# A change to a kernel

A Trainium2 kernel in raw Bass. Each change is traced through the code before it is run; then its result is given, and at the end why.

## The inputs

From the reference program:

~~~python
D_MODEL = 1024
BATCH = 1
SEQ = 512
DEPTH = 2
DEC_BATCH = 8
DEC_SEQ = 1
PAST_LEN = 2048
PAGE_SIZE = 128
MIX_HALF = D_MODEL // 2
SC_WIDTH = MIX_HALF
SC_K = 3
GLA_HEADS = 4
GLA_DV = MIX_HALF // GLA_HEADS
GLA_DK = GLA_DV // 2
GLA_RANK = 16
GLA_TAU = 16.0
GLA_CHUNK = 16
FOX_HEADS = 8
FOX_HD = MIX_HALF // FOX_HEADS
Q_BLOCK = 128
FOX_BIAS_LO = 3.0
FOX_BIAS_HI = 12.0
CF_WIDTH = MIX_HALF
CF_K = 31
D_FF = ((8 * D_MODEL + 3 * 256 - 1) // (3 * 256)) * 256
DN_ALPHA = (2 * DEPTH) ** 0.25
DN_BETA = (8 * DEPTH) ** -0.25
EPS = 1e-5
AB_SPLITS = (SC_WIDTH, SC_WIDTH, SC_WIDTH, GLA_HEADS * GLA_DK, GLA_HEADS * GLA_DK, GLA_HEADS * GLA_DV, GLA_HEADS * GLA_DV, GLA_RANK)
CD_SPLITS = (FOX_HEADS * FOX_HD, FOX_HEADS * FOX_HD, FOX_HEADS * FOX_HD, FOX_HEADS, CF_WIDTH, CF_WIDTH)
F32 = jnp.float32
kernel_name = 'hybrid_conv_gla_fox_conformer_step'
~~~

The reference program's inputs, by name, type and shape:

~~~text
x_prompt: float32 [1, 512, 1024]
x_sample: float32 [8, 1, 1024]
state_conv_a: float32 [8, 2, 512]
state_gla: float32 [8, 4, 64, 128]
cache_k: float32 [160, 128, 8, 64]
cache_v: float32 [160, 128, 8, 64]
cache_logf: float32 [160, 128, 8]
state_conv_d: float32 [8, 30, 512]
page_table: int32 [8, 16]
ab_w_in: float32 [1024, 3088]
ab_conv_w: float32 [3, 512]
gla_w_gate2: float32 [16, 256]
gla_b_gate: float32 [256]
gla_norm_g: float32 [128]
ab_w_out: float32 [1024, 1024]
cd_w_in: float32 [1024, 2568]
fox_b_f: float32 [8]
cf_conv_w: float32 [31, 512]
cf_conv_b: float32 [512]
cf_ln_g: float32 [512]
cf_ln_b: float32 [512]
cd_w_out: float32 [1024, 1024]
ffn_w_in: float32 [2, 1024, 5632]
ffn_w_out: float32 [2, 2816, 1024]
ln_g: float32 [2, 2, 1024]
ln_b: float32 [2, 2, 1024]
~~~

## The kernel

This version passes the check below. Parts that the changes do not touch are left out, as marked.

~~~python
from contextlib import ExitStack
import numpy as np
import concourse.bass as bass
from concourse import mybir
F32 = mybir.dt.float32
F32R = mybir.dt.float32r
BF16 = mybir.dt.bfloat16
I32 = mybir.dt.int32
ALU = mybir.AluOpType
ACT = mybir.ActivationFunctionType
AX = mybir.AxisListType.X
P = 128
D = 1024
KD = D // P
TP = 512
TS = 8
T = TP + TS
HT = T // 2
# ... lines 19 to 21 left out
PHYS = 160
DFF = 2816
KF = DFF // P
HALF_KF = KF // 2
# ... lines 26 to 33 stand in the diff
CLAMPED = "VectorE clamps the table to the cache's pages, and the sync engine waits for that"
GC = TP // P
LEVELS = 7
CF_TAPS = 31
# ... lines 38 to 40 left out
TILES_AB = 24
# ... lines 42 to 52 left out
PARAM_AT, _n = {}, 0
for _name, _w in _PARAMS:
    PARAM_AT[_name] = _n
    _n += _w
PARAM_COLS = _n
# ... lines 58 to 60 left out
def bass_hybrid_step(nc, A, O):
    with ExitStack() as ctx:
        base = (nc.sbuf_base + 31) // 32 * 32
        def at(name, shape, offset, dt=F32):
            return nc.alloc_sbuf_tensor_at(name, shape, dt, offset=base + offset)
        def sem(name):
            return ctx.enter_context(nc.semaphore(name))
        TB = T * 4
# ... lines 69 to 86 left out
        par = keep("par", [P, PARAM_COLS])
        con = keep("con", [P, CONST_COLS])
        mean = at("mean", [P, T], small[0])
# ... lines 90 to 103 left out
        small_c = keep("small_c", [P, 64])
# ... lines 105 to 109 left out
        eps_c = keep("eps_c", [P, 1])
# ... lines 111 to 114 left out
        ident = con[:, 0:128]
        ones = con[:, 128:256]
# ... lines 117 to 131 left out
        pj = at("pj", [P, TILES_AB, T], o_z)
        mh_ab = at("mh_ab", [P, KD, T], o_z, F32R)
        ml_ab = at("ml_ab", [P, KD, T], o_z + 16 * TB, F32R)
        o_g = o_z + TILES_AB * TB
        attn = at("attn", [P, GC * 4, P], o_g)
        vtok = at("vtok", [P, GC, 512], o_g + 8192)
        gla_o = at("gla_o", [P, 4, T], o_g + 24576)
        gla_s0 = at("gla_s0", [P, NB, 2, P], o_g + 24576 + 8320)
        assert 24576 + 8320 + 8192 + TILES_AB * TB <= zone
        kwtok = at("kwtok", [P, GC, 256], o_xs)
        gla_s = at("gla_s", [P, GC, 2, P], o_xs + 4096)
        sam_q = at("sam_q", [P, NB, 2, 32], o_g + 28672)
# ... lines 144 to 149 stand in the diff
        r_t = at("r_t", [P, T], o_g + 24576)
        gcum = at("gcum", [P, 2, TP], o_g + 24576)
        loga = at("loga", [P, 2, T], o_g + 28672)
# ... lines 153 to 157 left out
        upad_flat = at("upad_flat", [P, 4 * U_ROW + TS], o_z + CD_A * TB)
        upad = upad_flat[:, 0:4 * U_ROW].rearrange("p (t n) -> p t n", t=4)
        o_k = o_z + TILES_CD * TB + 384
        assert (4 * U_ROW + TS) * 4 <= 4 * TB + 384
# ... lines 162 to 190 left out
        ps = ctx.enter_context(nc.psum_tensor("ps", [P, 8, 512], F32))
# ... lines 192 to 209 left out
        ln_middle = sem("ln_middle")
        ln_squared = sem("ln_squared")
        ln_sum = sem("ln_sum")
        ln_centered = sem("ln_centered")
        ln_sq = sem("ln_sq")
        ln_var = sem("ln_var")
        ln_veps = sem("ln_veps")
# ... lines 217 to 223 stand in the diff
        cd_scaled, cd_done = sem("cd_scaled"), sem("cd_done")
        gate_ready = sem("gate_ready")
        half_done = sem("half_done")
# ... lines 227 to 241 left out
        kv_sum, state_c, o_sum, o_copied = (sem(n) for n in ("kv_sum", "state_c", "o_sum", "o_copied"))
        sam_decay, sam_decayed, vsam_turned, vsam_copied, vb_sum, vb_used, sam_state, sq_staged, sam_rows, sam_o = (
            sem(n) for n in ("sam_decay", "sam_decayed", "vsam_turned", "vsam_copied", "vb_sum", "vb_used", "sam_state", "sq_staged", "sam_rows", "sam_o"))
        rms_squared, token_sum, rms_std, root_ready, root_cast, g_silu, conv_y, y_ab = (
            sem(n) for n in ("rms_squared", "token_sum", "rms_std", "root_ready", "root_cast", "g_silu", "conv_y", "y_ab"))
# ... lines 247 to 266 left out
        PH = {}
        s0 = t0 = 0
        for name, slots, tiles in (("ab_in", 24, 24), ("ab_out", 8, 16), ("f0_in", 44, 44), ("f0_out", 16, 8),
                                   ("cd_in", 20, 20), ("cd_out", 8, 16), ("f1_in", 44, 44), ("f1_out", 16, 8)):
# ... lines 271 to 274 left out
        def halves(ap):
            return ap.rearrange("p (h n) -> p h n", h=2)
        @block.sync
        def _(sp):
# ... lines 279 to 281 left out
            def weight_slot(name, i, j, first=False):
                if not first:
                    sp.wait_ge(w_rest, PH[name][0] + 4 * i + j + 1 - RAW)
                src = A["w_" + name][bass.ds(4 * i + j, 1)].rearrange("o p n -> p (o n)")
                sp.dma_start(raw[:, j, 0:BLOCKS.get(name, KD) * P], src).then_inc(w_landed[j], 16)
            for h in range(2):
                sp.dma_start(raw[:, 0, 512 * h:512 * h + 512], A["w_ab_in"][0, :, 512 * h:512 * h + 512]).then_inc(w_first_in[h], 16)
                sp.dma_start(x[:, h:h + 1, :], A["xt"][:, h:h + 1, :]).then_inc(x_in[h], 16)
            sp.dma_start(x[:, 2:4, :], A["xt"][:, 2:4, :]).then_inc(x_in[2], 16)
            sp.dma_start(x[:, 4:6, :], A["xt"][:, 4:6, :]).then_inc(x_in[3], 16)
            sp.dma_start(x[:, 6:8, :], A["xt"][:, 6:8, :]).then_inc(x_in[4], 16)
            weight_slot("ab_in", 0, 1, first=True)
            sp.dma_start(par[:], A["params"]).then_inc(par_in, 16)
            sp.sem_inc(w_landed[0], 16)
            weight_slot("ab_in", 0, 2, first=True)
            weight_slot("ab_in", 0, 3, first=True)
            sp.dma_start(con[:], A["consts"]).then_inc(con_in, 16)
            sp.dma_start(imask[:], A["imask"]).then_inc(state_in, 16)
            sp.dma_start(table[:], A["table"]).then_inc(state_in, 16)
            sp.dma_start(conv_a_state[:], A["conv_a_state"]).then_inc(state_in, 16)
            sp.dma_start(gla_s0[:], A["gla_state"]).then_inc(state_in, 16)
# ... lines 303 to 306 left out
            sp.wait_ge(table_clamped, 1)
# ... lines 308 to 322 left out
            sp.dma_start(w_f[:], A["w_f"]).then_inc(par_in, 16)
# ... lines 324 to 327 left out
            def page_slot(cache, ids, count):
                sp.wait_ge(pages_free, count + 1)
# ... lines 330 to 351 left out
            sp.wait_ge(slot_used, SPLIT + PH["cd_in"][0] + TILES_CD)
            sp.dma_start(conv_state[:], A["conv_d_state"]).then_inc(state_in, 16)
            with sp.Fori(1, NB) as b:
# ... lines 355 to 357 left out
            weights("cd_out", 1)
            with sp.Fori(0, 11) as i:
                weights("f1_in", i)
# ... lines 361 to 370 stand in the diff
            sp.wait_ge(logf_sent, 16)
            sp.wait_ge(conv_sent, 16)
        @block.scalar
        def _(act):
# ... lines 375 to 379 left out
            def rounded(i4, n, j, b):
                act.wait_ge(w_landed[j], i4)
                act.wait_ge(slot_used, n + 1)
                nc.scalar.activation(wh[:, j % SPLIT, 0:b * P], raw[:, j, 0:b * P], ACT.Copy).then_inc(w_rounded, 1)
# ... lines 384 to 421 left out
            def split_rows(dst, src, k):
                nc.scalar.activation(dst[:, k, 0:T], src, ACT.Copy).then_inc(x_hi, 1)
            def scaled_and_rounded(name, idx, i, j):
                _, slots, t, tiles = PH[name]
                if (4 * i + j + 1) % (slots // tiles):
                    return
                m, at = (4 * i + j + 1) * tiles // slots - 1, PARAM_AT["ln_gb"] + 16 * LN_OF[idx]
# ... lines 429 to 444 left out
            def halves_before_ln(name, idx, inside=None):
                s, _, t, _ = PH[name]
# ... lines 447 to 467 left out
            def squares(idx, part):
                for k in range(4 * part, 4 * part + 4):
                    act.wait_ge(ln_centered, LN_BASE[idx] + k + 1)
                    nc.scalar.activation(sq[:, k, :], x[:, k, :], ACT.Square).then_inc(ln_sq, 1)
            def deviation(idx):
                act.wait_ge(ln_var, LN_OF[idx] + 1)
                nc.scalar.activation(halves(rstd[:]), ps[:, 4:6, 0:HT], ACT.Sqrt, bias=eps_c[:, 0:1], scale=1.0 / D)\
                    .then_inc(ln_std, 1)
            def scaled_row(idx, k):
                at = PARAM_AT["ln_gb"] + 16 * LN_OF[idx] + 2 * k
                act.wait_ge(ln_scaled, LN_BASE[idx] + k + 1)
                nc.scalar.activation(x[:, k, :], x[:, k, :], ACT.Identity, bias=par[:, at + 1:at + 2],
                                     scale=par[:, at:at + 1]).then_inc(ln_out, 1)
            def squares_of(idx):
                base = LN_BASE[idx]
# ... lines 483 to 489 left out
            def product_and_squares(name, idx):
                after_tile = squares_of(idx)
                product(name, lambda i, j: after_tile(2 * i + j // 2) if j % 2 == 1 else None, peeled=2)
# ... lines 493 to 504 stand in the diff
                    t = gate_0 if first else gate_t
                    at = 2 if first else 0
                    act.wait_ge(gate_scaled, m0 + m + 1)
                    nc.scalar.activation(t[:], t[:], ACT.Silu, bias=wgb[:, at, 1:2]).then_inc(gate_ready, 1)
                def hidden(m, first=False):
                    act.wait_ge(hid_ready, m0 + m + 2)
                    nc.scalar.activation(hh[:, bass.ds(m, 1), :].rearrange("p o n -> p (o n)"), (up_0 if first else hid_t)[:], ACT.Copy)\
# ... lines 512 to 552 left out
            nc.scalar.activation(wh[:, 1, 0:KD * P], raw[:, 1, 0:KD * P], ACT.Copy).then_inc(w_first_hi, 1)
# ... lines 554 to 556 left out
            nc.scalar.activation(causal_b[:], con[:, 904:1032], ACT.Copy).then_inc(setup, 1)
            act.wait_ge(setup, 2)
            def level_exps(levels):
                for l in levels:
                    act.wait_ge(lv_diff, l + 1)
                    nc.scalar.activation(gdiff[:, l % 2], gdiff[:, l % 2], ACT.Exp, scale=1.0 / 16.0).then_inc(lv_exp, 1)
            def linear_attention(i):
                if i == 0:
                    act.wait_ge(z_sum, 1)
                    for t in range(2):
                        last = nc.scalar.activation(halves(zpre[:, t, :]), ps[:, 4 + 2 * t:6 + 2 * t, 0:HT], ACT.Identity,
                                                    bias=par[:, PARAM_AT["b_gate"] + t:PARAM_AT["b_gate"] + t + 1])
# ... lines 569 to 571 left out
                    nc.scalar.activation(zexp[:], zexp[:], ACT.Ln, bias=1.0).then_inc(z_log, 1)
                elif i == 1:
# ... lines 574 to 578 left out
                    nc.scalar.activation(tiny[:].rearrange("p (a b) -> p a b", a=2), loga[:, :, TP:T], ACT.Exp,
                                         scale=1.0 / 16.0).then_inc(sam_decay, 1)
                    level_exps((0, 1))
                elif i == 2:
                    act.wait_ge(vsam_turned, 1)
                    nc.scalar.activation(vsam[:], ps[0:NB, 7, :], ACT.Copy).then_inc(vsam_copied, 1)
                elif i == 5:
                    for j in range(2):
                        act.wait_ge(acc_free[j], TILES_AB // 2 + 1)
                    nc.scalar.activation(pj[:, AB_G:AB_G + 4, :], pj[:, AB_G:AB_G + 4, :], ACT.Silu).then_inc(g_silu, 1)
            def exps_inside(i, j):
# ... lines 590 to 594 left out
                if (i, j) == (5, 0):
                    act.wait_ge(kw_diff, 1)
                    nc.scalar.activation(gdiff[:, 0], gdiff[:, 0], ACT.Exp, scale=1.0 / 16.0)
                    nc.scalar.activation(gdiff[:, 1], gcum[:], ACT.Exp, scale=1.0 / 16.0).then_inc(kw_exp, 1)
                    act.wait_ge(sam_rows, 1)
                    nc.scalar.activation(sam_copy[:], ps[:, 6, :], ACT.Copy).then_inc(sam_rows, 1)
                elif (i, j) == (5, 1):
# ... lines 602 to 608 left out
                    nc.scalar.activation(rms_sq[:, :, TP:T], gla_o[:, :, TP:T], ACT.Square).then_inc(rms_squared, 1)
                elif (i, j) == (5, 2):
                    act.wait_ge(conv_y, 1)
                    for k in range(4):
                        split_rows(mh_ab, pj[:, AB_HV + k, :], k)
            product("ab_in", inside=exps_inside, behind=linear_attention)
            act.wait_ge(kw_turned, 1)
            for c in range(GC):
                last = nc.scalar.activation(kwtok[:, c, :], ps[:, 6 + c // 2, 256 * (c % 2):256 * (c % 2) + 256], ACT.Copy)
            last.then_inc(kw_tok, 1)
            def outputs_of(two):
                act.wait_ge(o_sum, two + 1)
                for c in (2 * two, 2 * two + 1):
                    at_ = 256 * (c % 2)
                    last = nc.scalar.activation(gla_o[:, :, P * c:P * c + P].rearrange("p (a c) t -> p c a t", c=2),
                                                ps[:, 4 + 2 * two:6 + 2 * two, at_:at_ + 256].rearrange("p c (a t) -> p c a t", a=2), ACT.Copy)
                last.then_inc(o_copied, 1)
                act.wait_ge(o_copied, two + 1)
                cols = slice(256 * two, 256 * two + 256)
# ... lines 628 to 634 stand in the diff
                    outputs_of(0)
# ... lines 636 to 642 stand in the diff
                    deviations_of(1)
                    act.wait_ge(y_ab, 3)
                    for h in range(4):
# ... lines 646 to 649 left out
            def forget_logits(h):
                act.wait_ge(f_sum, 2 * h + 2)
                nc.scalar.activation(frow[0][:, HT * h:HT * h + HT], ps[:, 4, 0:HT], ACT.Identity,
                                     bias=par_of("b_f", 1)).then_inc(f_read, 1)
            def forget_parts(h):
                act.wait_ge(f_sum, 2 * h + 1)
                nc.scalar.activation(frow[1][:, HT * h:HT * h + HT], ps[:, 4, 0:HT], ACT.Copy).then_inc(f_read, 1)
            def forget_gates():
# ... lines 658 to 661 left out
                nc.scalar.activation(frow[3][:], frow[2][:], ACT.Exp, scale=-1.0).then_inc(f_log, 1)
            def shifted(i, j, done, func=ACT.Identity):
                act.wait_ge(cd_scaled, done + 1)
                dst = pj2[:, CD_GROUPS[i] + j, :]
                nc.scalar.activation(dst, dst, func, bias=wgb[:, 4 * i + j, 1:2]).then_inc(cd_done, 1)
            def gate_shifted(t):
                act.wait_ge(cd_scaled, 4 + t + 1)
                dst = pj2[:, CD_GATE + t, :]
                nc.scalar.activation(dst, dst, ACT.Sigmoid, bias=wgb[:, 4 + 2 * t, 1:2]).then_inc(cd_done, 1)
            def score_rows_of(part):
                act.wait_ge(pages_free, 16 * part + 20)
                act.wait_ge(kt_done, part)
                nc.scalar.activation(score_rows[:], ps[:, 5 + 2 * part, :], ACT.Copy).then_inc(ks_copied, 1)
# ... lines 675 to 686 left out
            def probabilities(n):
                w, b = P * (UNIT_TILES[n % 4] + 1), n % 2
                act.wait_ge(r_ready, n + 1)
                for h2 in range(2):
                    last = nc.scalar.activation(prob[:, b, h2, 0:w], prob[:, b, h2, 0:w], ACT.Copy,
                                                scale=tiny[:, 8 + 2 * b + h2:9 + 2 * b + h2])
# ... lines 693 to 743 left out
            def conv_out():
                g, b = par_of("cf_g", 4), par_of("cf_lb", 4)
                for k in range(4):
                    act.wait_ge(cv_scaled, k + 1)
                    nc.scalar.activation(pj2[:, CD_GATE + k, :], pj2[:, CD_GATE + k, :], ACT.Silu,
                                         bias=b[:, k:k + 1], scale=g[:, k:k + 1]).then_inc(cv_out, 1)
# ... lines 750 to 786 left out
        def _(pool):
# ... lines 788 to 833 left out
            def hidden(name):
                m0 = 0 if name == "f0_in" else 22
                def tile(i, j):
                    if j % 2 == 1:
# ... lines 838 to 840 left out
                        nc.gpsimd.tensor_tensor(hl[:, bass.ds(m, 1), :].rearrange("p o n -> p (o n)"), src[:],
                                                hh[:, bass.ds(m, 1), :].rearrange("p o n -> p (o n)").bitcast(F32),
                                                ALU.subtract).then_inc(hid_split, 1)
# ... lines 844 to 854 left out
            nc.gpsimd.memset(eps_c[:], EPS).then_inc(setup, 1)
            pool.sem_inc(hid_split, 1)
            for h in range(2):
                pool.wait_ge(w_first_hi, h + 1)
                nc.gpsimd.tensor_tensor(wl[:, 0, 512 * h:512 * h + 512], raw[:, 0, 512 * h:512 * h + 512],
                                        wh[:, 0, 512 * h:512 * h + 512].bitcast(F32), ALU.subtract).then_inc(w_first_lo, 1)
# ... lines 861 to 871 left out
            pool.dma_start(O["conv_a_p"], pj[:, AB_CG:AB_CG + 4, TP - 2:TP]).then_inc(out_sent, 16)
# ... lines 873 to 875 left out
            for j in range(4):
                next_rest("ab_out", 0, j, False)
                if j == 2:
                    pool.wait_ge(state_c, GC)
                    pool.dma_start(O["gla_p"], gla_s[:, GC - 1]).then_inc(out_sent, 16)
# ... lines 881 to 907 left out
            nc.gpsimd.tensor_tensor(pj2[:, U:U + 4, TP:T], prod_d[:, :, :, 0], par_of("cf_b", 4)[:, :, None].to_broadcast([P, 4, TS]),
# ... lines 909 to 916 left out
            pool.dma_start(O["conv_d_s"], conv_state_out[:]).then_inc(out_sent, 16)
            pool.wait_ge(logf_sent, 16)
            product("cd_out")
# ... lines 920 to 933 stand in the diff
            pe.sem_inc(pages_free, 4)
            def idle_products(count):
                for _ in range(count):
                    nc.tensor.matmul(ps[:, 7, 0:264], q_wide[:, 0, 0:P], q_wide[:].rearrange("p a n -> p (a n)")[:, 0:264], start=True, stop=True)
            pe.wait_ge(dve_own, 1)
            idle_products(5)
# ... lines 940 to 952 left out
            def product(name, split=None, idx=None, ln=None, rows=x_rows, order=range(KD), behind_tile=None, behind_body=None,
                        behind_slot=None, inside=None):
                s, slots, t, _ = PH[name]
                hi, lo = rows
                end = T if ln is None else TX
                def body(i, first_slots=False, behind=None):
                    for j in range(4):
# ... lines 960 to 978 left out
                        else:
                            pe.wait_ge(acc_free[j % 2], t // 2 + i * 2 + j // 2 + 1)
                            out = [ps[:, 2 * (j % 2) + h, 0:end - HT if h else HT] for h in range(2)]
                            for nth, k in enumerate(order):
                                if first_weights and k == 4:
                                    pe.wait_ge(w_first_lo, 2)
                                if first_slots and j == 0:
                                    if ln is not None and k == 0:
                                        pe.wait_ge(gb_split, LN_OF[ln] + 1)
# ... lines 988 to 1031 left out
            def product_halves(name, split, rows, first, behind=None):
                s, _, t, _ = PH[name]
# ... lines 1034 to 1077 left out
            def level_scores(l):
# ... lines 1079 to 1082 left out
                for u in range(GC * 4):
                    h2, hp, c = u % 2, u // 2 % 2, u // 4
                    r0, place = 64 * h2, 2 * c + hp
# ... lines 1086 to 1091 left out
            def diagonal_scores(part):
                pe.wait_ge(lv_kept, LEVELS - 1 + part)
                for u in range(8):
                    h2, hp, c = u % 2, u // 2 % 2, 2 * part + u // 4
                    r0, place = 64 * h2, 2 * (c % 2) + hp
# ... lines 1097 to 1130 left out
            def sample_values(part):
                pe.wait_ge(lv_kept, 2 + 2 * part)
                for b in range(4 * part, 4 * part + 4):
                    for h2 in range(2):
                        r0 = 64 * h2
# ... lines 1136 to 1139 left out
            def sample_rows():
# ... lines 1141 to 1143 left out
                for part in range(2):
                    for hp in range(2):
                        for g in range(4):
                            b, place = 4 * part + g, 2 * part + hp
# ... lines 1148 to 1170 left out
            def gate_rows():
                pe.wait_ge(par_in, 16)
                for h in range(2):
                    for two in range(2):
                        for g in range(4):
                            k = 4 * two + g
                            a = PARAM_AT["w_r"] + 32 * k
                            mm = nc.tensor.matmul(ps[32 * g:32 * g + 32, 4 + h, 0:HT], par[:, a:a + 32], x[:, k, HT * h:HT * h + HT],
                                                  start=two == 0, stop=two == 1)
                mm.then_inc(r_sum, 1)
            product("ab_in", split=0, behind_slot=gate_rows, behind_body=linear_attention, inside=attention_inside)
            def keys_turned():
                pe.wait_ge(kw_ready, 1)
                pe.wait_ge(lv_kept, LEVELS + 1)
                for c in range(GC):
                    for hp in range(2):
                        mm = nc.tensor.transpose(ps[:, 6 + c // 2, 256 * (c % 2) + P * hp:256 * (c % 2) + P * hp + P],
                                                 qk[0][:, hp, P * c:P * c + P], ident)
                mm.then_inc(kw_turned, 1)
            def chunk_states():
                pe.wait_ge(kw_tok, 1)
                pe.wait_ge(v_tok, 1)
# ... lines 1193 to 1203 stand in the diff
                        for h2 in range(2):
                            h = 2 * hp + h2
                            mm = nc.tensor.matmul(ps[:, 4 + 2 * two + h2, at_:at_ + P], vtok[:, c, P * h:P * h + P],
                                                  attn[:, 8 * h2 + 2 * c + hp, :], start=True, stop=c == 0)
                        for h2 in range(2):
                            r0 = 64 * h2
                            if c > 0:
                                mm = nc.tensor.matmul(ps[:, 4 + 2 * two + h2, at_:at_ + P], gla_s[r0:r0 + 64, c - 1, hp, :],
                                                      qk[1][r0:r0 + 64, hp, P * c:P * c + P], start=False, stop=True)
                mm.then_inc(o_sum, 1)
            def sums_of(two):
# ... lines 1215 to 1236 stand in the diff
                    keys_turned()
                elif m == 1:
                    chunk_states()
                elif m == 2:
# ... lines 1241 to 1253 left out
            def forget_logits(h):
                if h == 0:
                    pe.wait_ge(par_in, 32)
                    pe.wait_ge(ln_out, LN_BASE[1] + KD)
# ... lines 1258 to 1275 left out
            def scores(n):
# ... lines 1277 to 1284 left out
                for h2 in range(2):
                    r0 = 64 * h2
                    nc.tensor.matmul(ps[:, h2, 0:w], pj2[r0:r0 + 64, CD_Q + pair, P * tt:P * tt + P],
                                     pj2[r0:r0 + 64, CD_K + pair, 0:w], start=True, stop=False)
                for h2 in range(2):
                    r0 = 64 * h2 + 32 * (pair % 2)
# ... lines 1291 to 1295 left out
            def key_slots(i, j):
# ... lines 1297 to 1317 left out
                if (i, j) == (1, 1):
                    pe.wait_ge(later_in, 1)
                    pe.wait_ge(ln_centered, LN_BASE[1] + KD)
# ... lines 1321 to 1375 left out
            def outputs(n):
# ... lines 1377 to 1380 left out
                for c in range(tt + 1):
                    for h2 in range(2):
                        r0 = 64 * h2
# ... lines 1384 to 1450 left out
            def deviations_by_token():
                pe.wait_ge(ln_veps, 1)
                for c in range(5):
                    t = min(P * c, T - P)
                    mm = nc.tensor.matmul(ps[:, 4, c:c + 1], rstd[:, t:t + P], ident[:, 0:1], start=True, stop=True)
                mm.then_inc(token_sum, 1)
            def deviations_cast():
                pe.wait_ge(root_ready, 3)
                pe.wait_ge(acc_free[1], PH["f1_out"][2] // 2 + 3 + 2)
                for c, t, behind in ((0, 0, P), (1, P, 2 * P), (2, 2 * P, HT), (2, HT, 3 * P), (3, 3 * P, TP), (4, TP, T)):
                    row = t - min(P * c, T - P)
# ... lines 1462 to 1475 stand in the diff
            own = [0]
            V = nc.vector
            def link(ins):
# ... lines 1479 to 1485 left out
            def copy_tile(name, dst, m, j):
                dve.wait_ge(slot_used, m + (SPLIT + PH[name][0] + 1))
                V.tensor_copy(dst[:, bass.ds(m, 1), :].rearrange("p o (h n) -> p (o h) n", h=2), acc(j))\
                    .then_inc(acc_free[j % 2], 1)
            def copy_tiles(name, dst, first, behind):
                with dve.Fori(first // 2, behind // 2) as i:
                    for j in range(2):
                        copy_tile(name, dst, i * 2 + j, j)
            def residual_and_center(name, idx):
# ... lines 1495 to 1497 left out
                for m in range(tiles):
# ... lines 1499 to 1511 left out
                    if m >= 4:
                        first = done
                        while done < (3, 5, 7, 8)[m - 4]:
                            k = CENTERED[done]
                            V.scalar_tensor_tensor(out=halves(x[:, k, :]), in0=ps[:, 4:6, 0:HT], scalar=-1.0 / (P * GUESS),
                                                   in1=halves(x[:, k, :]), op0=ALU.mult, op1=ALU.add).then_inc(ln_centered, 1)
# ... lines 1518 to 1529 left out
            def residual(name, idx):
# ... lines 1531 to 1533 left out
                for m in range(tiles):
# ... lines 1535 to 1542 left out
                    if m == 0:
                        dve.wait_ge(gb_hi, LN_OF[idx] + 1)
                        V.tensor_tensor(xl[:, :, T:TX], par[:, at:at + 16].rearrange("p (k c) -> p k c", c=2),
                                        xh[:, :, T:TX].bitcast(F32), ALU.subtract).then_inc(gb_split, 1)
                    dve.wait_ge(x_hi, hi + m + 1)
                    V.scalar_tensor_tensor(out=xl[:, m, 0:T], in0=x[:, m, :], scalar=par[:, at + 2 * m:at + 2 * m + 1],
                                           in1=xh[:, m, 0:T].bitcast(F32), op0=ALU.mult, op1=ALU.subtract).then_inc(x_split, 1)
            def of_half(name, half, m):
                s, _, t, _ = PH[name]
# ... lines 1552 to 1560 left out
            def second_halves(name, idx):
                s, _, t, _ = PH[name]
                at = PARAM_AT["ln_gb"] + 16 * LN_OF[idx]
                hi = {0: 2, 1: 3, 3: 5}[idx] * KD
                for m in range(KD):
                    of_half(name, 1, m)
                    dve.wait_ge(acc_free[m % 2], (t + KD + m) // 2 + 1)
                    V.tensor_tensor(halves(x[:, m, :]), halves(x[:, m, :]), acc(m), ALU.add).then_inc(acc_free[m % 2], 1)
# ... lines 1569 to 1573 left out
                    if m == 0:
                        dve.wait_ge(gb_hi, LN_OF[idx] + 1)
                        V.tensor_tensor(xl[:, :, T:TX], par[:, at:at + 16].rearrange("p (k c) -> p k c", c=2),
                                        xh[:, :, T:TX].bitcast(F32), ALU.subtract).then_inc(gb_split, 1)
                    dve.wait_ge(x_hi, hi + m + 1)
                    V.scalar_tensor_tensor(out=xl[:, m, 0:T], in0=x[:, m, :], scalar=par[:, at + 2 * m:at + 2 * m + 1],
                                           in1=xh[:, m, 0:T].bitcast(F32), op0=ALU.mult, op1=ALU.subtract).then_inc(x_split, 1)
            def mean_of_rows(idx):
                dve.wait_ge(ln_sum, LN_OF[idx] + 1)
                link(V.tensor_scalar(halves(mean[:]), ps[:, 6:8, 0:HT], 1.0 / D, None, ALU.mult))
            def center(idx, ks):
                for k in ks:
                    V.scalar_tensor_tensor(out=halves(x[:, k, :]), in0=ps[:, 6:8, 0:HT], scalar=-1.0 / D,
                                           in1=halves(x[:, k, :]), op0=ALU.mult, op1=ALU.add).then_inc(ln_centered, 1)
            def add_squares(idx):
                dve.wait_ge(ln_sq, LN_BASE[idx] + KD)
                link(V.tensor_tensor(sq[:, 0:4, :], sq[:, 0:4, :], sq[:, 4:8, :], ALU.add))
                V.tensor_tensor(sq[:, 0:2, :], sq[:, 0:2, :], sq[:, 2:4, :], ALU.add).then_inc(ln_sq_added, 1)
            def inverse_deviation(idx):
                dve.wait_ge(ln_std, LN_OF[idx] + 1)
                link(V.reciprocal(rstd[:], rstd[:]))
            def scale_row(idx, k):
                V.tensor_tensor(x[:, k, :], x[:, k, :], rstd[:], ALU.mult).then_inc(ln_scaled, 1)
            def mean_taken(dst, j, at, copied, count):
                V.tensor_copy(wgb[:, at, :], ps[:, 2 * j + 1, HT:HT + 2]).then_inc(wgb_ready, 1)
                dve.wait_ge(wgb_ready, copied)
                V.scalar_tensor_tensor(out=halves(dst), in0=halves(mean[:]), scalar=wgb[:, at, 0:1], in1=acc(j),
                                       op0=ALU.mult, op1=ALU.subtract).then_inc(acc_free[j], 1)
                dve.wait_ge(acc_free[j], count)
            def scaled(dst):
                return V.scalar_tensor_tensor(out=dst, in0=dst, scalar=-1.0, in1=rstd[:], op0=ALU.mult, op1=ALU.mult)
            def normalise_last(idx):
                base = LN_BASE[idx]
                dve.wait_ge(ln_squared, 1)
# ... lines 1608 to 1630 stand in the diff
                    dve.wait_ge(x_hi, lo + k + 1)
                    V.tensor_tensor(xl[:, k, 0:T], src(k), xh[:, k, 0:T].bitcast(F32), ALU.subtract).then_inc(x_split, 1)
            def x_rows(k):
                return x[:, k, :]
            def hidden(name, idx):
                s, _, t, _ = PH[name]
# ... lines 1637 to 1688 left out
            link(V.memset(small_b[:], 0.0))
            rest_rows(x_rows, 0)
            copy_tiles("ab_in", pj, 0, 2)
# ... lines 1692 to 1697 stand in the diff
            link(V.scalar_tensor_tensor(out=loga[:], in0=zpre[:], scalar=0.0, in1=zexp[:], op0=ALU.min, op1=ALU.subtract))
            dve.sem_inc(log_a, 1)
# ... lines 1700 to 1706 stand in the diff
            dve.wait_ge(state_in, 64)
            V.tensor_scalar(table[:], table[:], 0, PHYS - 1, ALU.max, ALU.min).then_inc(table_clamped, 1)
            def level_diff(l):
# ... lines 1710 to 1712 left out
                mid = g[:, :, half - 1:half].to_broadcast([P, 2 * TP // (2 * half), half])
                V.tensor_tensor(d[:, :, half:], g[:, :, half:], mid, ALU.subtract)
                V.tensor_tensor(d[:, :, 0:half], mid, g[:, :, 0:half], ALU.subtract).then_inc(lv_diff, 1)
# ... lines 1716 to 1743 left out
            copy_tile("ab_in", pj, 8, 0)
# ... lines 1745 to 1766 left out
            def conv_gated():
                V.tensor_tensor(pj[:, Y:Y + 4, :], pj[:, Y:Y + 4, :], pj[:, AB_BG:AB_BG + 4, :], ALU.mult).then_inc(conv_y, 1)
                link(V.tensor_copy(conv_a_state[:, :, :, 0], conv_a_state[:, :, :, 1]))
                V.tensor_copy(conv_a_state[:, :, :, 1], pj[:, U:U + 4, TP:T]).then_inc(conv_a_ready, 1)
# ... lines 1771 to 1792 left out
            def kept_keys():
                dve.wait_ge(kw_exp, 1)
                V.tensor_tensor(qk[0][:], pj[:, AB_K:AB_K + 2, 0:TP], gdiff[:, 0], ALU.mult)
                V.tensor_tensor(qk[1][:], pj[:, AB_Q:AB_Q + 2, 0:TP], gdiff[:, 1], ALU.mult).then_inc(kw_ready, 1)
# ... lines 1797 to 1803 left out
            for i in range(2, 6):
                for j in range(4):
                    if 4 * i + j > 8:
                        copy_tile("ab_in", pj, 4 * i + j, j)
# ... lines 1808 to 1842 left out
                if i == 4:
                    dve.wait_ge(lv_qk, LEVELS)
                    V.tensor_tensor(gdiff[:, 0].rearrange("p t (n b) -> p (t n) b", b=P),
                                    g4[:, :, P - 1:P].to_broadcast([P, 8, P]), g4, ALU.subtract).then_inc(kw_diff, 1)
            for part in range(2):
                diagonal_keep(part)
            def chunk_state(c):
                dve.wait_ge(kv_sum, c + 1)
                if c > 0:
                    dve.wait_ge(state_c, c)
                for hp in range(2):
                    for h2 in range(2):
# ... lines 1855 to 1858 left out
                        else:
                            last = V.scalar_tensor_tensor(out=gla_s[r, c, hp, :], in0=gla_s[r, c - 1, hp, :],
                                                          scalar=gdiff[r, 1, hp, P * c + P - 1:P * c + P], in1=src,
                                                          op0=ALU.mult, op1=ALU.add)
                last.then_inc(state_c, 1)
            def tokens(two):
                return slice(TP, T) if two == 2 else slice(256 * two, 256 * two + 256)
            def gate_of(two):
                dve.wait_ge(rms_squared, 1 if two == 2 else two + 2)
                link(V.tensor_tensor(gla_o[:, :, tokens(two)], gla_o[:, :, tokens(two)], pj[:, AB_G:AB_G + 4, tokens(two)], ALU.mult))
            def sample_normed():
                dve.wait_ge(rms_std, 1)
                link(V.reciprocal(rms_sq[:, :, TP:T], rms_sq[:, :, TP:T]))
                V.scalar_tensor_tensor(out=gla_o[:, :, TP:T], in0=gla_o[:, :, TP:T], scalar=par_of("norm_g", 1),
# ... lines 1873 to 1879 stand in the diff
                V.scalar_tensor_tensor(out=rows, in0=rows, scalar=par_of("norm_g", 1),
                                       in1=ps[:, 4 + 2 * two:6 + 2 * two, :].rearrange("p k (h t) -> p (k h) t", h=2),
                                       op0=ALU.mult, op1=ALU.mult).then_inc(y_ab, 1)
            first_half("ab_out", 0)
            first_half("ab_out", 1)
            for c in range(GC):
# ... lines 1886 to 1900 left out
            for h in range(4):
                dve.wait_ge(x_hi, KD + 5 + h)
                V.tensor_tensor(ml_ab[:, 4 + h, :], gla_o[:, h, :], mh_ab[:, 4 + h, :].bitcast(F32), ALU.subtract).then_inc(x_split, 1)
# ... lines 1904 to 1915 left out
            def taken(m):
# ... lines 1917 to 1921 left out
                V.scalar_tensor_tensor(out=halves(tile_of(m)), in0=halves(mean[:]), scalar=wgb[:, m, 0:1], in1=acc(m),
                                       op0=ALU.mult, op1=ALU.subtract).then_inc(acc_free[m % 2], 1)
# ... lines 1924 to 1956 left out
            def stage_query(b):
# ... lines 1958 to 1962 left out
                at_ = 8 * (b % 4)
# ... lines 1964 to 2047 left out
            def stage_p(b):
# ... lines 2049 to 2052 left out
                at_ = 8 * (b % 4)
# ... lines 2054 to 2207 left out
LN_BASE = [0, 8, None, 16, 24]
LN_OF = [0, 1, None, 2, 3]
# ... lines 2210 to 2258 left out
def kernel(x_prompt, x_sample, state_conv_a, state_gla, cache_k, cache_v, cache_logf, state_conv_d, page_table,
# ... lines 2260 to 2282 left out
    par = np.zeros((P, PARAM_COLS), np.float32)
# ... lines 2284 to 2335 left out
~~~

## The check

Each version is built for the chip and then run in the instruction-level simulator with its race detector on. The run must end, and the outputs must be finite and agree with the reference within bounds. A version can fail by a data race, a semaphore race, a deadlock, NaN or inf, wrong values, a read of memory that it has not written, or a refusal by the build. The simulator fills memory that was never written with NaN and refuses most reads of bytes that still belong to an earlier tile.

## Change 1, to the kernel above

~~~diff
--- before.py
+++ after.py
@@ -26,8 +26,6 @@
 ALPHA = float(4 ** 0.25)
 EPS = 1e-5
 GUESS = 3
-POOL_CENTERED = (5, 6, 7)
-POOL_OUT = (2, 5)
 CENTERED = (3, 4, 0, 5, 1, 6, 2, 7)
 CENTERED_AT = {4: (0, 1, 2), 5: (3, 4), 6: (5, 6), 7: (7,)}
 NEG = -1e30
@@ -144,6 +142,7 @@
         sam_copy = at("sam_copy", [P, 512], o_g + 30720)
         gla_kv = at("gla_kv", [P, NB, 2, P], o_z + AB_V * TB)
         rms_sq = at("rms_sq", [P, 4, T], o_z + AB_Q * TB)
+        roots = at("roots", [P, 2, 256], o_g + 16384)
         gdiff = at("gdiff", [P, 2, 2, TP], o_g + 16384)
         zpre = at("zpre", [P, 2, T], o_g)
         zexp = at("zexp", [P, 2, T], o_g + 16384)
@@ -217,7 +216,6 @@
         ln_std = sem("ln_std")
         ln_scaled = sem("ln_scaled")
         ln_out = sem("ln_out")
-        ln_pool = sem("ln_pool")
         ln_sq_added = sem("ln_sq_added")
         gb_hi, gb_split = sem("gb_hi"), sem("gb_split")
         gate_scaled, up_scaled, wgb_ready = sem("gate_scaled"), sem("up_scaled"), sem("wgb_ready")
@@ -361,10 +359,7 @@
             with sp.Fori(0, 4) as i:
                 weights("f1_out", i)
             for first, behind in ((0, 2), (2, 4), (4, 6), (6, 7), (7, 8)):
-                by_pool = sum(k < behind for k in POOL_OUT)
-                sp.wait_ge(ln_out, 3 * KD + behind - by_pool)
-                if by_pool:
-                    sp.wait_ge(ln_pool, len(POOL_CENTERED) + by_pool)
+                sp.wait_ge(ln_out, 3 * KD + behind)
                 sp.dma_start(O["y"][:, first:behind, :], x[:, first:behind, :]).then_inc(y_sent, 16)
             sp.wait_ge(y_sent, 80)
             sp.wait_ge(out_sent, 16 * OUT_CD)
@@ -493,12 +488,10 @@
             def normalise_last(idx):
                 act.wait_ge(ln_sum, LN_OF[idx] + 1)
                 nc.scalar.activation(halves(rstd[:]), ps[:, 6:8, 0:HT], ACT.Square).then_inc(ln_squared, 1)
-                nc.scalar.activation(halves(mean[:]), ps[:, 6:8, 0:HT], ACT.Copy, scale=1.0 / D).then_inc(ln_squared, 1)
                 act.wait_ge(token_sum, 3)
                 nc.scalar.activation(small_c[:, 0:5], ps[:, 4, 0:5], ACT.Sqrt, bias=eps_c[:, 0:1], scale=1.0 / D).then_inc(ln_std, 1)
                 for k in range(KD):
-                    if k not in POOL_OUT:
-                        scaled_row(idx, k)
+                    scaled_row(idx, k)
             def gated(name, idx):
                 m0 = 0 if name == "f0_in" else 22
                 def gate(m, first=False):
@@ -628,7 +621,7 @@
                 nc.scalar.activation(rms_sq[:, :, cols], gla_o[:, :, cols], ACT.Square).then_inc(rms_squared, 1)
             def deviations_of(two):
                 act.wait_ge(token_sum, two + 1)
-                nc.scalar.activation(small_c[:, 8 * two:8 * two + 8], ps[:, 4 + 2 * two, 0:8], ACT.Sqrt, bias=eps_c[:, 0:1], scale=1.0 / P)\
+                nc.scalar.activation(roots[:, two, :], ps[:, 4 + 2 * two, 0:256], ACT.Sqrt, bias=eps_c[:, 0:1], scale=1.0 / P)\
                     .then_inc(rms_std, 1)
             def heads_beside(j):
                 if j == 0:
@@ -636,7 +629,7 @@
                 elif j == 1:
                     outputs_of(1)
                     act.wait_ge(token_sum, 1)
-                    nc.scalar.activation(rms_sq[:, :, TP:T], ps[:, 4, 32:32 + 4 * TS].rearrange("p (h b) -> p h b", h=4),
+                    nc.scalar.activation(rms_sq[:, :, TP:T], ps[:, 4, 256:256 + 4 * TS].rearrange("p (h b) -> p h b", h=4),
                                          ACT.Sqrt, bias=eps_c[:, 0:1], scale=1.0 / P).then_inc(rms_std, 1)
                     deviations_of(0)
                 elif j == 2:
@@ -920,14 +913,6 @@
             pool.wait_ge(out_sent, 16 * OUT_CD)
             product("f1_in", hidden("f1_in"))
             squares_added("f1_out", 4)
-            pool.wait_ge(ln_squared, 2)
-            for k in POOL_CENTERED:
-                nc.gpsimd.tensor_tensor(x[:, k, :], x[:, k, :], mean[:], ALU.subtract).then_inc(ln_pool, 1)
-            for k in POOL_OUT:
-                at_ = PARAM_AT["ln_gb"] + 16 * LN_OF[4] + 2 * k
-                pool.wait_ge(ln_scaled, LN_BASE[4] + k + 1)
-                nc.gpsimd.tensor_scalar(x[:, k, :], x[:, k, :], par[:, at_:at_ + 1], par[:, at_ + 1:at_ + 2], ALU.mult, ALU.add)\
-                    .then_inc(ln_pool, 1)
         @block.tensor
         def _(pe):
             pe.sem_inc(slot_used, SPLIT)
@@ -1193,11 +1178,13 @@
                 pe.wait_ge(lv_kept, LEVELS + 2)
                 for c in range(GC):
                     for hp in range(2):
-                        mm = nc.tensor.matmul(ps[:, 4 + c, 256 * hp:256 * hp + 256], kwtok[:, c, P * hp:P * hp + P],
-                                              vtok[:, c, 256 * hp:256 * hp + 256], start=True, stop=True)
+                        for h2 in range(2):
+                            r0, at_ = 64 * h2, 256 * hp + P * h2
+                            mm = nc.tensor.matmul(ps[r0:r0 + 64, 4 + c, at_:at_ + P], kwtok[:, c, P * hp + r0:P * hp + r0 + 64],
+                                                  vtok[:, c, at_:at_ + P], start=True, stop=True)
                     mm.then_inc(kv_sum, 1)
             def outputs_of(two):
-                pe.wait_ge(state_c, GC)
+                pe.wait_ge(state_c, 2 * two + 2)
                 for c in (2 * two, 2 * two + 1):
                     for hp in range(2):
                         at_ = 256 * (c % 2) + P * hp
@@ -1215,22 +1202,18 @@
                 pe.wait_ge(o_copied, two + 1)
                 pe.wait_ge(rms_squared, two + 2)
                 if two == 0:
-                    nc.tensor.matmul(ps[:, 4, 32:32 + 4 * TS].rearrange("p (h b) -> p h b", h=4), ones, rms_sq[:, :, TP:T],
+                    nc.tensor.matmul(ps[:, 4, 256:256 + 4 * TS].rearrange("p (h b) -> p h b", h=4), ones, rms_sq[:, :, TP:T],
                                      start=True, stop=True)
-                for c in range(2):
-                    for h in range(4):
-                        t = P * (2 * two + c)
-                        mm = nc.tensor.matmul(ps[:, 4 + 2 * two, 4 * c + h:4 * c + h + 1], rms_sq[:, h, t:t + P], ones[:, 0:1],
-                                              start=True, stop=True)
+                for h in range(4):
+                    mm = nc.tensor.matmul(ps[32 * h:32 * h + 32, 4 + 2 * two, 0:256], ones[:, 0:32],
+                                          rms_sq[:, h, 256 * two:256 * two + 256], start=True, stop=True)
                 mm.then_inc(token_sum, 1)
             def roots_cast(two):
                 pe.wait_ge(root_ready, two + 1)
-                for c in range(2):
-                    for h in range(4):
-                        at_ = 8 * two + 4 * c + h
-                        place = 256 * (h % 2) + P * c
-                        mm = nc.tensor.matmul(ps[:, 4 + 2 * two + h // 2, place:place + P], small_c[:, at_:at_ + 1].to_broadcast([P, P]), ident,
-                                              start=True, stop=True)
+                for h in (0, 2, 1, 3):
+                    place = 256 * (h % 2)
+                    mm = nc.tensor.matmul(ps[:, 4 + 2 * two + h // 2, place:place + 256], ones[32 * h:32 * h + 1, :],
+                                          roots[32 * h:32 * h + 1, two, :], start=True, stop=True)
                 mm.then_inc(root_cast, 1)
             def heads_behind(m):
                 if m == 0:
@@ -1462,14 +1445,9 @@
                     mm = nc.tensor.matmul(ps[:, 2 + t // HT, t % HT:t % HT + behind - t], small_c[:, 8 + c:9 + c].to_broadcast([P, P]),
                                           ident[:, row:row + behind - t], start=True, stop=True)
                 mm.then_inc(root_cast, 1)
-            def idle_products(count):
-                for _ in range(count):
-                    nc.tensor.matmul(ps[:, 5, 0:P], ones, ident, start=True, stop=True)
             product("f1_out", idx=4)
             sums(4)
-            idle_products(4)
             deviations_by_token()
-            idle_products(2)
             deviations_cast()
         @block.vector
         def _(dve):
@@ -1608,23 +1586,19 @@
                 def center(k):
                     return V.scalar_tensor_tensor(out=halves(x[:, k, :]), in0=ps[:, 6:8, 0:HT], scalar=-1.0 / D,
                                                   in1=halves(x[:, k, :]), op0=ALU.mult, op1=ALU.add).then_inc(ln_middle, 1)
+                center(0)
                 dve.wait_ge(ln_var, LN_OF[idx] + 1)
                 V.scalar_tensor_tensor(out=halves(rstd[:]), in0=halves(rstd[:]), scalar=-1.0 / D, in1=ps[:, 0:2, 0:HT],
                                        op0=ALU.mult, op1=ALU.add).then_inc(ln_veps, 1)
-                dve.wait_ge(ln_squared, 2)
-                center(0)
-                for k in range(1, 3):
+                for k in range(1, 5):
                     center(k)
                 dve.wait_ge(ln_std, LN_OF[idx] + 1)
                 V.reciprocal(small_c[:, 8:13], small_c[:, 0:5]).then_inc(root_ready, 1)
-                for k in range(3, KD - len(POOL_CENTERED)):
+                for k in range(5, KD):
                     center(k)
                 dve.wait_ge(root_cast, 3)
                 for k in range(KD):
-                    if k in POOL_CENTERED:
-                        dve.wait_ge(ln_pool, k - POOL_CENTERED[0] + 1)
-                    else:
-                        dve.wait_ge(ln_middle, k + 1)
+                    dve.wait_ge(ln_middle, k + 1)
                     V.tensor_tensor(halves(x[:, k, :]), halves(x[:, k, :]), ps[:, 2:4, 0:HT], ALU.mult).then_inc(ln_scaled, 1)
             def rest_rows(src, lo):
                 for k in range(KD):
@@ -1692,6 +1666,7 @@
             dve.wait_ge(r_sum, 1)
             V.tensor_copy(halves(r_t[:]), ps[:, 4:6, 0:HT]).then_inc(r_copied, 1)
             copy_tiles("ab_in", pj, 2, 4)
+            copy_tile("ab_in", pj, 4, 0)
             dve.wait_ge(par_in, 16)
             dve.wait_ge(con_in, 16)
             dve.wait_ge(z_log, 1)
@@ -1700,7 +1675,8 @@
             for t in range(2):
                 last = V.tensor_tensor_scan(gcum[:, t, :], scan_on, loga[:, t, 0:TP], 0.0, ALU.mult, ALU.add)
             link(last)
-            copy_tiles("ab_in", pj, 4, 8)
+            copy_tile("ab_in", pj, 5, 1)
+            copy_tiles("ab_in", pj, 6, 8)
             dve.wait_ge(acc_free[0], 4 + 1)
             dve.wait_ge(acc_free[1], 4 + 1)
             link(V.tensor_scalar(pj[:, AB_Q:AB_Q + 2, :], pj[:, AB_Q:AB_Q + 2, :], 64 ** -0.5, None, ALU.mult))
@@ -1873,7 +1849,7 @@
                                        in1=rms_sq[:, :, TP:T], op0=ALU.mult, op1=ALU.mult).then_inc(y_ab, 1)
             def roots_of(two):
                 dve.wait_ge(rms_std, two + 2)
-                V.reciprocal(small_c[:, 8 * two:8 * two + 8], small_c[:, 8 * two:8 * two + 8]).then_inc(root_ready, 1)
+                V.reciprocal(roots[:, two, :], roots[:, two, :]).then_inc(root_ready, 1)
             def normed(two):
                 dve.wait_ge(root_cast, two + 1)
                 rows = gla_o[:, :, tokens(two)]
~~~

### Trace

1. Hunks in diff order.
 - Constants: `POOL_CENTERED` and `POOL_OUT` go.
 - Buffers: `roots` [P,2,256] F32, 2048 bytes a partition, at `o_g + 16384`, sharing bytes with `gdiff` and `zexp`.
 - Semaphores: `ln_pool` goes.
 - Sync: output waits become `ln_out >= 3*KD + behind`.
 - Scalar, last norm: the copy into `mean` goes; all eight `scaled_row` run.
 - Scalar, heads: square roots go into `roots` from 256 columns of bank 4 or 6; the sample sums move to columns 256:288 of bank 4.
 - Pool: its centering and output rows go.
 - Tensor: `chunk_states` computes 64-row blocks; `outputs_of` waits for `2*two + 2`; `sums_of` and `roots_cast` change shape; the idle products in bank 5 go.
 - Vector, last norm: `center(0)` comes before the `ln_var` wait, and all rows are centered here.
 - Vector, start: tile 4 of `ab_in` is copied before the gate logs.
 - Vector, heads: the reciprocal works on `roots`.

2. Output waits. `ln_out` is incremented by the scalar engine's `scaled_row`. The last norm has `LN_BASE[4] = 24 = 3*KD`, and now contributes 8. The waits are 26, 28, 30, 31 and 32. Rows finish in order k = 0 to 7, so `behind = 8` needs 32, which is reached. The removed `ln_pool` waits covered pool-written rows; no row is pool-written any more.

3. Last norm, vector side. `center(0)` runs after `dve.wait_ge(ln_squared, 1)`. Could the scalar engine still be reading banks 6 and 7? `ln_squared` is attached to the Square that reads `ps[:, 6:8, 0:HT]`; the second read, into `mean`, is removed. Nothing remaining on that engine reads those banks here, so the collision which the wait for 2 avoided is gone.

4. Does `center(0)` overwrite `x[:,0]` while its uncentered value is still needed? The sum matmuls end in `ln_sum`, for which the scalar engine waits before its Square. The squares on the scalar engine belong to `product_and_squares`, placed before `normalise_last`; that queue is strict FIFO per the Trainium skill, and the later Square's `ln_squared` completes behind them. The variance product comes from squares, not from `x`, as far as printed; the body of `squares_added` is left out. The vector-side edge thus rests on `ln_squared >= 1`.

5. Counts. `center` increments `ln_middle` for k = 0, 1..4, 5..7: eight in total. The scale loop waits for `ln_middle >= k + 1`: 1, middle 5, last 8. `ln_scaled` then reaches 24 + k + 1, which `scaled_row` awaits. `rstd` is written by the Square, then read and written by the vector operation after `ln_squared`, then read by the tensor engine after `ln_veps`. `root_ready`, `token_sum` and `root_cast` still reach 3, with two from the heads and one here. The instruction into `ln_veps` now has `center(0)` before it, but shares no bytes with it.

6. Removed idle products wrote bank 5, and no wait went with them. `deviations_by_token` keeps `ln_veps`; `deviations_cast` keeps `root_ready` and `acc_free[1]`.

7. Tile 4 moved. Order on the vector engine: tiles 2, 3, then `copy_tile("ab_in", pj, 4, 0)`, then the `z_log` wait and the scan, then 5, then 6 and 7. Parity is right: 4 uses acc 0, 5 uses acc 1. Can it deadlock? Tile 4 needs the tensor engine to finish it, and `z_log` needs only `z_sum` and the scalar engine. A cycle would need the tensor engine to await `log_a` or the scan before tile 4. The known consumer of `loga`, the sample decay on the scalar engine, is in branch i == 1, behind slot group 1, which contains tile 4. The wait lines inside `attention_inside` are not printed. `acc_free[0]` still gets 4 from the tile copies for the later `4 + 1` waits, so the count is unmoved.

8. `chunk_states`. For c, hp, h2: output `ps[r0:r0+64, 4+c, 256*hp + 128*h2 : +128]`, from `kwtok` columns `128*hp + r0` and `vtok` of head 2hp+h2. First trip: rows 0:64, bank 4, columns 0:128; last: rows 64:128, bank 7, columns 384:512. These are the diagonal blocks of the former full product. `gla_s[r, c, hp, :]` has row range r, and the operand `src` likely sits on those rows too. Its definition is left out, but only the diagonal block has a meaning for a head. M = 64 at partition 0 or 64 is a legal column tile, and every group is one start-and-stop matmul.

9. `outputs_of` now waits for 2, then 4. `two = 0` writes banks 4 and 5, whose `kv` sums were read by `chunk_state(0)` and `chunk_state(1)`: `state_c` 2. It reads `gla_s` at c - 1 = 0. `two = 1` writes banks 6 and 7 and reads states 1 and 2: `state_c` 4. While `two = 0` runs, the vector engine may read banks 6 and 7, which are different banks. This closes on both memory and data.

10. `sums_of`. For h = 0..3 the output is `ps[32h:32h+32, 4 + 2*two, 0:256]`, stationary `ones[:, 0:32]`, K = 128, moving 256 columns. The quadrants are disjoint column tiles with one row tile, which may share a bank. The sample product writes columns 256:288 first; a later start clears bits, not data. Together all 128 partitions of columns 0:256 are written before the square root reads them, so no unwritten PSUM is read. The scale 1/P matches a sum over 128 channels. The sample view keeps 4*TS = 32 columns on both writer and reader.

11. `roots` bytes. Size 2048 from `o_g + 16384` covers only `gdiff[:,0,0,:]`; `chunk_state` uses `gdiff[r, 1, ...]`, 4096 bytes further. The last reader of `gdiff[:,0]` is `kept_keys`, which leads to `kw_ready`, `kw_turned`, `kw_tok`, `kv_sum`, `state_c`, `o_sum`, `o_copied`, `token_sum`; the scalar write waits on the last. `vtok` ends at 16384 and `gla_o` begins at 24576. The later tenant of this address, past `o_k = o_z + 41984` against `roots` at `o_z + 66304`, is in lines left out; whether it is loaded before `roots_cast(1)` cannot be shown.

12. `roots_cast`. K = 1, rows 32h, both operands at the same partition, fp32, starts 0, 32, 64, 96: legal. h = 0 goes to bank 4 columns 0:256, 2 to bank 5 columns 0:256, 1 to bank 4 columns 256:512, 3 to bank 5 columns 256:512. This matches `normed`'s `(k h)`. Row r of `roots` at 32h holds head h. Suspicion: different row tiles into one bank collide if in flight together, and the Trainium skill warns that software must order them. Heads 0 and 1 share bank 4 with only head 2 between. On the chip the starts could overlap, and no line fully closes that. They do write disjoint columns, start and stop on one in-order queue, so data races on bytes do not arise.

13. Square root, reciprocal and cast: `rms_std` 2 then 3, `root_ready` 1 then 2, in the order the readers await. Old `small_c` uses for the heads are all replaced, and its last-norm columns 0:5 and 8:13 are written before reading.

14. Weighing. Arithmetic, counts and the printed orderings hold. The riskiest new accesses are the two row tiles per bank in `roots_cast`, spaced only by the order `(0, 2, 1, 3)`, and the reuse at `o_g + 16384`, whose earlier tenant is closed by the `token_sum` wait. No failure follows from printed lines; a pass is forecast, with a data race the main alternative.

Verdict before the run: it passes the check (chance of passing: 73 in 100).

### Result

The version failed with a data race.

~~~text
PsumBankConflict: PSUM bank conflict (core 0): PE WRITE(ps) and the earlier PE WRITE(ps) both use PSUM bank 4, partitions 0-31, and nothing orders them: the earlier instruction is PE instruction #1569 and engine PE is only synchronized with PE instructions through #1540. PSUM collision: two Tensor Engine matmuls from different row tiles (stationary operands at SBUF partitions 0 and 32, tiling mode 32x128) write the same PSUM bank quadrant (partitions 0-127 and 0-127) without ordering. The PE array runs different row tiles of one tiling mode concurrently; on trn2 this is NRT error 1004 (PSUM_COLLISION) at 4 or more fp32 columns per matmul and silently wrong sums at 1-2 columns.
Prior Instruction I-4894 :  PE Matmult wait:S[root_ready]>=1 out=[dt.float32@ps_set+2048:[[4096, 128], [1, 256]]] in=[dt.float32@roots_98_set:[[512, 1], [1, 256]], dt.float32@con_56_set+128:[[1044, 1], [1, 128]]] start_tensor_calc=True stop_tensor_calc=True tile_size=(32, 128) tile_position=(0, 0) 
Current Instruction I-4896 :  PE Matmult out=[dt.float32@ps_set+2304:[[4096, 128], [1, 256]]] in=[dt.float32@roots_98_set+16384:[[512, 1], [1, 256]], dt.float32@con_56_set+33536:[[1044, 1], [1, 128]]] start_tensor_calc=True stop_tensor_calc=True tile_size=(32, 128) tile_position=(32, 0) 
~~~

## Trying a fix

Step 12 found it. Heads 0 and 1 in `roots_cast` have stationary rows at partitions 0 and 32 and share bank 4; heads 2 and 3 share bank 5 likewise. PE is synchronized only through #1540, before #1569. A repair can supply a completion wait between the pairs.

~~~diff
--- before.py
+++ after.py
@@ -218,4 +218,5 @@
         ln_out = sem("ln_out")
         ln_sq_added = sem("ln_sq_added")
+        even_cast = sem("even_cast")
         gb_hi, gb_split = sem("gb_hi"), sem("gb_split")
         gate_scaled, up_scaled, wgb_ready = sem("gate_scaled"), sem("up_scaled"), sem("wgb_ready")
@@ -1212,4 +1213,7 @@
                 pe.wait_ge(root_ready, two + 1)
                 for h in (0, 2, 1, 3):
+                    if h == 1:
+                        mm.then_inc(even_cast, 1)
+                        pe.wait_ge(even_cast, two + 1)
                     place = 256 * (h % 2)
                     mm = nc.tensor.matmul(ps[:, 4 + 2 * two + h // 2, place:place + 256], ones[32 * h:32 * h + 1, :],
~~~

The increment sits on head 2's matmul, which completes after head 0's, so the wait orders both before heads 1 and 3 write banks 4 and 5, and likewise banks 6 and 7. The counts are 1 and 2, one per call, so no deadlock arises; the new semaphore takes the place of `ln_pool`. The risk left is a second fault that this one hid, likely in the reuse of the `roots` bytes or the reordered tile 4. Chance of passing: 85 in 100.

The patched version passed the check.

The pass confirms that completion of head 2's matmul, which follows head 0's, orders both pairs of row tiles; the patched version was not run on a chip. It cures the fault and keeps the one-row casts and the rest of the change. It gives up the overlap of heads 0 and 2 with heads 1 and 3. The forecast second fault did not show. The existing `root_cast` could perhaps carry the wait instead, with its readers' counts raised.

## Why change 1 failed

The deciding rule is in the message and on the Trainium skill's PSUM page: different row tiles of one tiling mode may not write one bank × quadrant at once, disjoint columns or not, and software must order them. Before the change each cast read all 128 rows of `small_c` through `to_broadcast([P, P])`, so there was a single row tile and queue order was enough.

A chip would be exposed: at 256 columns the message gives error 1004 when the two collide. Whether they do overlap on a chip was not tried.

The trace in hindsight. Step 12 went wrong. It found the very pair and said "no line fully closes that", yet moved on because "They do write disjoint columns, start and stop on one in-order queue". Disjoint columns do not help, since the rule goes by bank and quadrant, and in-order start and completion does not stop row tiles from running concurrently.

Step 14 then called the order `(0, 2, 1, 3)` spacing and forecast a pass, keeping a data race only as the main alternative, although the check reports this PSUM bank conflict as a data race.

The printed lines sufficed: `ones[32 * h:32 * h + 1, :]` gives the row tile, `ps[:, 4 + 2 * two + h // 2, ...]` gives the bank and all four quadrants, and no wait stands inside the loop. The patched version puts one there.

To carry over. When a full-height matmul becomes short-K matmuls at different start partitions, list row tile, tiling mode, bank and quadrants for each, and require a completion wait or an explicit drain between any two different row tiles of one tiling mode that share a bank and quadrant; disjoint columns or an interposed matmul do not order them.
